# A change to a kernel

A Trainium2 kernel in raw Bass. Each change is traced through the code before it is run; then its result is given, and at the end why.

## The inputs

From the reference program:

~~~python
D_MODEL = 2048
BATCH = 1
SEQ = 256
DEPTH = 1
HEAD_DIM = 128
A_HEADS = 12
DILATED_PATTERNS = ((128, 1), (512, 4), (2048, 16))
B_HEADS = 8
M_HEADS = 4
M_HEAD_DIM = 256
MEM_LEN = 256
A_WIDTH = A_HEADS * HEAD_DIM
B_WIDTH = B_HEADS * HEAD_DIM
M_WIDTH = M_HEADS * M_HEAD_DIM
N_BRANCH = 3
BLK = 128
REL_BUCKETS = 32
REL_MAX_DIST = 2048
EPS = 1e-6
IN_WIDTHS = (A_WIDTH, A_WIDTH, A_WIDTH, A_WIDTH,
             B_WIDTH, B_WIDTH, B_WIDTH, B_WIDTH, B_HEADS,
             M_WIDTH, M_WIDTH, N_BRANCH * D_MODEL)
IN_COLS = 4 * A_WIDTH + 4 * B_WIDTH + B_HEADS + 2 * M_WIDTH + N_BRANCH * D_MODEL
kernel_name = "hybrid_gated_dilated_fox_memory_block"
_drawn_inputs = setup_inputs
def setup_inputs(seed: int = 0) -> dict:
    key = jax.random.key(seed)
    ks = jax.random.split(key, 20)
    f32 = jnp.float32
    def gain(k, shape):
        return 1.0 + 0.02 * jax.random.normal(k, shape, f32)
    return {
        "x": jax.random.normal(ks[0], (BATCH, SEQ, D_MODEL), f32),
        "mem": jax.random.normal(ks[1], (BATCH, MEM_LEN, D_MODEL), f32),
        "norm_g": gain(ks[2], (DEPTH, D_MODEL)),
        "mem_norm_g": gain(ks[3], (DEPTH, D_MODEL)),
        "w_in": jax.random.normal(ks[4], (DEPTH, D_MODEL, IN_COLS), f32) * D_MODEL ** -0.5,
        "b_forget": jnp.linspace(2.0, 6.0, B_HEADS, dtype=f32)[None]
                    + 0.1 * jax.random.normal(ks[5], (DEPTH, B_HEADS), f32),
        "b_gate": 0.02 * jax.random.normal(ks[6], (DEPTH, N_BRANCH, D_MODEL), f32),
        "rel_bias": 0.1 * jax.random.normal(ks[7], (REL_BUCKETS, A_HEADS), f32),
        "q_norm_a": gain(ks[8], (DEPTH, HEAD_DIM)),
        "k_norm_a": gain(ks[9], (DEPTH, HEAD_DIM)),
        "q_norm_b": gain(ks[10], (DEPTH, HEAD_DIM)),
        "k_norm_b": gain(ks[11], (DEPTH, HEAD_DIM)),
        "q_norm_m": gain(ks[12], (DEPTH, M_HEAD_DIM)),
        "k_norm_m": gain(ks[13], (DEPTH, M_HEAD_DIM)),
        "w_mem_kv": jax.random.normal(ks[14], (DEPTH, D_MODEL, 2 * M_WIDTH), f32) * D_MODEL ** -0.5,
        "w_proj_a": jax.random.normal(ks[15], (DEPTH, A_WIDTH, D_MODEL), f32) * A_WIDTH ** -0.5,
        "w_proj_b": jax.random.normal(ks[16], (DEPTH, B_WIDTH, D_MODEL), f32) * B_WIDTH ** -0.5,
        "w_proj_m": jax.random.normal(ks[17], (DEPTH, M_WIDTH, D_MODEL), f32) * M_WIDTH ** -0.5,
        "w_out": jax.random.normal(ks[18], (DEPTH, D_MODEL, D_MODEL), f32) * D_MODEL ** -0.5,
    }
def setup_inputs(seed=0):
    import zlib
    import numpy as np
    out = dict(_drawn_inputs(seed))
    spreads = {}
    factors = {'norm_g': 8.0,
     'mem_norm_g': 8.0,
     'b_gate': 8.0,
     'rel_bias': 8.0,
     'q_norm_a': 8.0,
     'k_norm_a': 8.0,
     'q_norm_b': 8.0,
     'k_norm_b': 8.0,
     'q_norm_m': 8.0,
     'k_norm_m': 8.0}
    for name, (base, spread) in spreads.items():
        noise = np.random.default_rng([zlib.crc32(name.encode()), seed]).standard_normal(out[name].shape)
        drawn = base * np.exp(spread * noise) if base else spread * noise
        out[name] = __import__('jax').numpy.asarray(drawn.astype(out[name].dtype))
    for name, factor in factors.items():
        out[name] = (out[name] * factor).astype(out[name].dtype)
    return out
~~~

## The kernel

This version passes the check below. Parts that the changes do not touch are left out, as marked.

~~~python
import math
import numpy as np
import concourse.bass as bass
from concourse import mybir
from concourse.alu_op_type import AluOpType as ALU
F32 = mybir.dt.float32
F32R = mybir.dt.float32r
ACT = mybir.ActivationFunctionType
AX = mybir.AxisListType
P = 128
D = 2048
S = 256
TT = S // P
KT = D // P
CW = 512
A_HEADS, B_HEADS, M_HEADS, HD, MD = 12, 8, 4, 128, 256
# ... lines 17 to 20 left out
M0 = F0 + B_HEADS
G0 = M0 + 2 * MW
NCOLS = G0 + 3 * D
EPS = 1e-6
MASKED = 1e30
LK = 4
UK = 2
RING = 4
CU = KT // UK
# ... lines 30 to 35 left out
AB_GROUPS = A_GROUPS + B_GROUPS
GROUPS = M_GROUPS + AB_GROUPS
NCH = D // CW
OZ_M, OZ_A, OZ_B = 0, PROJ_K[0], PROJ_K[0] + PROJ_K[1]
SEG = 3 * P
# ... lines 41 to 49 left out
U_OZ = (17, 18)
U_SQ = (10, 18)
U_NORM = (13, 21)
U_EVAC = (18, 26)
U_SPLIT = (23, 24)
# ... lines 55 to 60 stand in the diff
    def sb(name, shape, dt=F32):
        return nc.alloc_sbuf_tensor(name, shape, dt)
    hT = [sb("hT_hi", [P, KT, S], F32R), sb("hT_lo", [P, KT, S], F32R)]
    mT = [sb("mT_hi", [P, KT, S], F32R), sb("mT_lo", [P, KT, S], F32R)]
    ozT = [sb("ozT_hi", [P, sum(PROJ_K), S], F32R), sb("ozT_lo", [P, sum(PROJ_K), S], F32R)]
    raw = sb("w_raw", [P, RING, LK, CW])
    whi = sb("w_hi", [P, RING, UK, CW], F32R)
    wlo = sb("w_lo", [P, RING, UK, CW], F32R)
    group = sb("group", [P, 8 * 1024])
    def part(at, n):
        return group[:, at:at + n]
    qT = part(0, 1024).rearrange("p (b s) -> p b s", b=4)
    kT = part(1024, 1024).rearrange("p (b s) -> p b s", b=4)
    v_sb = part(2048, 1024).rearrange("p (t c) -> p t c", t=TT)
    silz = part(3072, 1024).rearrange("p (t c) -> p t c", t=TT)
    qn = part(4096, 1024).rearrange("p (t c) -> p t c", t=TT)
# ... lines 77 to 85 stand in the diff
    res = [part(0, 1024), part(1024, 1024), part(5120, 1024), part(5120 + 4 * SEG, 1024)]
    res = [r.rearrange("p (t c) -> p t c", t=TT) for r in res]
    cst = sb("cst", [P, P + S + S])
    ident = cst[:, 0:P]
    tri = cst[:, P:P + S]
    causal = cst[:, P + S:P + 2 * S]
    oh = sb("oh", [33, SEG])
    rel = sb("rel", [33, A_HEADS])
    dvec = oh[0:A_HEADS, :]
    gains = sb("gains", [P, 8])
    gq = sb("gq", [P, AB_GROUPS + 2])
    gk = sb("gk", [P, AB_GROUPS + 2])
    gcur = sb("gcur", [P, 2])
    wf = sb("wf", [P, KT, B_HEADS])
    wf_hi, wf_lo = (o[:, 0, 0:KT * B_HEADS].rearrange("p (k h) -> p k h", k=KT) for o in ozT)
    bf = sb("bf", [P, B_HEADS])
    ls = [sb(f"ls{i}", [P, TT, B_HEADS]) for i in range(8)]
# ... lines 103 to 108 stand in the diff
    hrx = sb("hrx", [P, TT])
    ss = sb("ss", [P, 8])
    ms = sb("ms", [P, 8])
    rs = sb("rs", [P, 8])
    rmin = sb("rmin", [P, 8])
    den = sb("den", [P, 8])
    inv = sb("inv", [P, 8])
    spare = sb("spare", [P, 2])
    rden = sb("rden", [P, 8])
    rel_dram = nc.dram_tensor("rel_by_distance", (A_HEADS, SEG), F32, kind="Internal").ap()
    bias_dram = nc.dram_tensor("bias_tiles", (AB_GROUPS, P, 4, SEG), F32, kind="Internal").ap()
    acc = [[nc.alloc_psum_tensor(f"acc{c}{t}", [P, CW], F32) for t in range(TT)] for c in range(2)]
    side = [nc.alloc_psum_tensor(f"side{i}", [P, CW], F32) for i in range(4)]
    x_banks = side + acc[1] + side[0:2]
# ... lines 123 to 129 stand in the diff
    chunk_taken = sem("chunk_taken")
    scores_done, logits_done, probs_done = sem("scores_done"), sem("logits_done"), sem("probs_done")
    probT_done, probT_copied, pv_done = sem("probT_done"), sem("probT_copied"), sem("pv_done")
    inv_done, rden_done, oz_done = sem("inv_done"), sem("rden_done"), sem("oz_done")
    ozT_done, oz_hi, oz_lo = sem("ozT_done"), sem("oz_hi"), sem("oz_lo")
    squares, sums, means, roots = sem("squares"), sem("sums"), sem("means"), sem("roots")
    qkT_done, qkT_evac = sem("qkT_done"), sem("qkT_evac")
    z_tanh, gains_set = sem("z_tanh"), sem("gains_set")
    bias_in, bias_out = sem("bias_in"), sem("bias_out")
    gb_in, gate_tanh = sem("gb_in"), sem("gate_tanh")
    mixed, mergedT_done, m_hi, m_lo = sem("mixed"), sem("mergedT_done"), sem("m_hi"), sem("m_lo")
# ... lines 141 to 148 stand in the diff
    mem_v = mem.rearrange("b (t p) d -> (b t) p d", p=P)
    out_v = out.rearrange("b (t p) d -> (b p) t d", p=P)
    x_c = x.rearrange("b (t p) d -> (b p) t d", p=P)
    w_in_v = w_in.rearrange("l (p k) n -> (l p) k n", k=KT)
    w_kv_v = w_mem_kv.rearrange("l (p k) n -> (l p) k n", k=KT)
# ... lines 154 to 165 left out
    with block as block:
        @block.sync
        def _(sp):
            sp.dma_start(ident, consts[:, 0:P]).then_inc(ident_in, 16)
            for t in range(TT):
                sp.dma_start(raw[:, 2 + t].rearrange("p k c -> p (k c)"), x_v[t]).then_inc(x_in[t], 16)
            def load(view, col, k, slot):
                sp.dma_start(raw[:, slot], view[:, k:k + LK, bass.ds(col, CW)]).then_inc(load_in[slot], 16)
            def loads(chunks, u0, before):
                i = 0
                for view, col, tiles in chunks:
                    for k in range(0, tiles, LK):
                        slot = i % RING
                        if i >= RING:
                            sp.wait_ge(lo_done, at(u0, 2 * (i - RING) + 2))
                        elif before is not None:
                            sp.wait_ge(lo_done, at(u0, 2 * (last_use(slot, before) - before) + 2))
                        elif slot >= 2:
# ... lines 184 to 194 stand in the diff
                loads([(w, c, KT) for w, c in body_chunks(kind, b)], u0, before)
            for b in range(M_GROUPS):
                body("m", b, b * BODY_U, None if b == 0 else 2 * CU)
            ab0 = M_GROUPS * BODY_U
            body("a", 0, ab0, 2 * CU)
            with sp.Fori(1, A_GROUPS) as b:
                body("a", b, ab0 + b * BODY_U, 2 * CU)
            with sp.Fori(A_GROUPS, AB_GROUPS) as b:
                body("b", b, ab0 + b * BODY_U, 2 * CU)
            def merge(n, first, u0, before):
                c = (n - first) * CW
                views = [(w_in_v[:, :, G0 + i * D:], KT) for i in (2, 0, 1)]
                views += [(w_pm, PROJ_K[0]), (w_pa, PROJ_K[1]), (w_pb, PROJ_K[2])]
                loads([(w[:, :, first * CW:], c, tiles) for w, tiles in views], u0, before)
            m0 = GROUPS * BODY_U
            merge(0, 0, m0, 2 * CU)
            with sp.Fori(1, NCH) as n:
                merge(n, 1, m0 + n * MERGE_U, MERGE_U // 2)
            loads([(w_o, n * CW, KT) for n in range(NCH)], m0 + NCH * MERGE_U, MERGE_U // 2)
        @block.gpsimd
        def _(pool):
            pool.memset(half[:], -0.5).then_inc(pre["half"], 1)
# ... lines 217 to 228 stand in the diff
            pool.wait_ge(pre["rootx"], 1)
            pool.tensor_tensor(rsx[:, 2:4], msx[:, 2:4], half[:, 0:2], ALU.pow).then_inc(pre["rootm"], 1)
            for i in range(2 * M_GROUPS):
                pool.wait_ge(means, i + 1)
                pool.tensor_tensor(rs[:, 0:4], ms[:, 0:4], half[:, 0:4], ALU.pow).then_inc(roots, 1)
            with pool.Fori(2 * M_GROUPS, 2 * GROUPS) as i:
                pool.wait_ge(means, i + 1)
                pool.tensor_tensor(rs[:], ms[:], half[:], ALU.pow).then_inc(roots, 1)
        @block.scalar
        def _(act):
            def hi(u0, s, lc, before=BODY_U):
                ld = s // 2
                slot = ld % RING
                act.wait_ge(load_in[slot], at(16 * lc[slot], 16 * (ld // RING + 1)))
                if s >= RING:
                    act.wait_ge(unit_used, at(u0, s - RING + 1))
                elif not (isinstance(u0, int) and u0 == 0):
                    act.wait_ge(unit_used, at(u0, last_use(s, before) - before + 1))
# ... lines 247 to 252 stand in the diff
                    col = i if w == 1 else 4 + 2 * (i - 4)
                    act.dma_start(gains[:, col:col + w], g.rearrange("l (h p) -> p (l h)", p=P))\
                       .then_inc(small_in, 16)
# ... lines 256 to 265 stand in the diff
                    k = 2 * j + i
# ... lines 267 to 311 stand in the diff
                act.wait_ge(unit_used, CU * c + CU)
# ... lines 313 to 319 stand in the diff
                r = t + (TT if kind == "m" and w else 0)
                act.activation(qn[:, t], acc[w][t][:], ACT.Square, scale=rsx[:, r:r + 1]).then_inc(squares, 1)
# ... lines 322 to 328 stand in the diff
                act.activation(silz[:, t], acc[1][t][:], ACT.Tanh, scale=hrx[:, t:t + 1]).then_inc(z_tanh, 1)
            def evac(kind, norm, which, bank, g):
                dst = (qT, kT)[which]
# ... lines 332 to 337 stand in the diff
                    for i in range(2):
                        o = act.activation(dst[:, 2 * bank + i], ps[:, i * S:(i + 1) * S], ACT.Copy,
                                           scale=(gq, gk)[which][:, AB_GROUPS + i:AB_GROUPS + i + 1])
                else:
                    act.wait_ge(gains_set, at(g, 1 - M_GROUPS))
                    o = act.activation(dst[:, 2 * bank:2 * bank + 2], ps[:], ACT.Copy,
                                       scale=gcur[:, which:which + 1])
                o.then_inc(qkT_evac, 1)
            def exps(kind, a, step):
                act.wait_ge(logits_done, at(2 * a, step + 1))
                if kind == "m":
                    if a > 0:
                        act.wait_ge(pv_done, 2 * a)
                    for t in range(TT):
                        i = 2 * step + t
                        o = act.activation(probs_m[:, step, t], side[step][:, t * S:(t + 1) * S], ACT.Exp,
                                           bias=rmin[:, i:i + 1], scale=-1.0, accum_out=den[:, i:i + 1])
                else:
                    for h in (2 * step, 2 * step + 1):
                        for i, c0, n in ((2 * h, 0, 2 * P), (2 * h + 1, 2 * P, P)):
                            o = act.activation(probs[:, h, c0:c0 + n], probs[:, h, c0:c0 + n], ACT.Exp,
                                               bias=rmin[:, i:i + 1], scale=-1.0, accum_out=den[:, i:i + 1])
                o.then_inc(probs_done, 1)
            def split_oz(k0, a, bank):
                act.wait_ge(ozT_done, at(2 * a, bank + 1))
                act.wait_ge(pre["fb"], 1)
                act.activation(ozT[0][:, bass.ds(k0 + 2 * bank, 2)], side[bank][:], ACT.Copy).then_inc(oz_hi, 1)
            def attention(kind, a, k0, s):
                if s in U_PROBS:
                    exps(kind, a, U_PROBS.index(s))
                if s in U_SPLIT:
                    split_oz(k0, a, U_SPLIT.index(s))
            def body(kind, g, b, lc, attn):
# ... lines 371 to 381 stand in the diff
                    else:
                        if s in U_Z:
                            z_post(attn[1], U_Z.index(s))
                        attention(*attn, s)
# ... lines 386 to 391 left out
                    if attn is not None and kind == "ab" and s == 11:
                        if not (isinstance(b, int) and b == 0):
# ... lines 394 to 409 left out
            def merged_split(n, bank):
                act.wait_ge(mergedT_done, at(2 * n, bank + 1))
                act.wait_ge(unit_used, M_GROUPS * BODY_U)
                act.activation(mT[0][:, bass.ds(4 * n + 2 * bank, 2)], side[bank][:], ACT.Copy).then_inc(m_hi, 1)
            def merge(n, attn):
                lc = [base[s] + n * merge_l[s] for s in range(RING)]
                for s in range(MERGE_U):
                    hi(m0 + n * MERGE_U, s, lc, BODY_U if attn else MERGE_U)
# ... lines 418 to 423 left out
                    if s == 7:
# ... lines 425 to 429 left out
                        else:
                            act.wait_ge(chunk_taken, 2 * (4 * GROUPS + 6 * n))
                            for i, src in enumerate((2, 0, 1)):
                                act.dma_start(gate_b[:, i], b_gate[0, src:src + 1, bass.ds(n * CW, CW)]
                                              .to_broadcast([P, CW])).then_inc(gb_in, 16)
                    for i in range(3):
                        for t in range(TT):
                            if s == 8 * i + 11 + t:
                                act.wait_ge(chunk_taken, at(2 * (4 * GROUPS + 6 * n), 2 * i + t + 1))
                                act.activation(gates[i][:, t], gates[i][:, t], ACT.Tanh, scale=0.5)\
# ... lines 440 to 461 left out
        def _(dve):
            def lo(u0, s):
                dve.wait_ge(hi_done, at(u0, s + 1))
                dve.tensor_tensor(wlo[:, s % RING], raw[:, (s // 2) % RING, UK * (s % 2):UK * (s % 2) + UK],
                                  whi[:, s % RING].bitcast(F32), ALU.subtract).then_inc(lo_done, 1)
# ... lines 467 to 472 stand in the diff
                    k = 2 * j + i
                    o = dve.scalar_tensor_tensor(hT[1][:, k], x_banks[j][:, i * S:(i + 1) * S], gx[:, k:k + 1],
                                                 hT[0][:, k].bitcast(F32), ALU.mult, ALU.subtract)
                o.then_inc(pre["x_lo"], 1)
            def norm_sums(g, norm, kind):
                heads, dim = (4, HD) if kind == "ab" else (2, MD)
                dve.wait_ge(squares, at(2 * norm, 2))
                dve.reduce_sum(ss[:, 0:2 * heads], qn.rearrange("p t (h d) -> p (t h) d", d=dim), AX.X)\
                   .then_inc(sums, 1)
                dve.wait_ge(sums, at(norm, 1))
                dve.tensor_scalar(ms[:, 0:2 * heads], ss[:, 0:2 * heads], 1.0 / dim, EPS, ALU.mult, ALU.add)\
                   .then_inc(means, 1)
# ... lines 485 to 490 stand in the diff
                                         acc[w][t][:].rearrange("p (h d) -> p h d", d=dim), rsx[:, x:x + 1], r,
                                         ALU.mult, ALU.mult).then_inc(chunk_taken, 1)
            def silu(g, t):
                dve.wait_ge(z_tanh, at(2 * g, t + 1))
                dve.scalar_tensor_tensor(silz[:, t], silz[:, t], 1.0, acc[1][t][:], ALU.add, ALU.mult)\
                   .then_inc(chunk_taken, 1)
            def logits(kind, a, step):
                dve.wait_ge(scores_done, at(2 * a, step + 1))
                if kind == "m":
                    dve.tensor_reduce(rmin[:, 2 * step:2 * step + 2], side[step][:].rearrange("p (t c) -> p t c", t=TT),
# ... lines 501 to 504 left out
                dve.wait_ge(pre["crow"], 2)
                dve.memset(spare[:, step:step + 1], 0.0)
                for h in (2 * step, 2 * step + 1):
                    for i, c0, n in ((2 * h, 0, 2 * P), (2 * h + 1, 2 * P, P)):
                        o = dve.tensor_tensor_reduce(out=probs[:, h, c0:c0 + n], in0=side[h][:, c0:c0 + n],
                                                     in1=bias[:, h, c0:c0 + n], scale=1.0, scalar=3e38,
                                                     op0=ALU.add, op1=ALU.min, accum_out=rmin[:, i:i + 1])
                o.then_inc(logits_done, 1)
            def copy_probT(kind, a, step):
                dve.wait_ge(probT_done, at(2 * a, step + 1))
                if kind == "m":
                    o = dve.tensor_copy(probs_m[:, step].rearrange("p t c -> p (t c)"), side[step][:])
                else:
                    for h in (2 * step, 2 * step + 1):
                        o = dve.tensor_copy(probs[:, h], side[h][:, 0:SEG])
# ... lines 520 to 546 left out
            def split_oz(k0, a, bank):
                dve.wait_ge(oz_hi, at(2 * a, bank + 1))
                dve.tensor_tensor(ozT[1][:, bass.ds(k0 + 2 * bank, 2)], side[bank][:].rearrange("p (k s) -> p k s", k=2),
                                  ozT[0][:, bass.ds(k0 + 2 * bank, 2)].bitcast(F32), ALU.subtract).then_inc(oz_lo, 1)
            def attention(kind, a, k0, s):
                if s in U_LOGITS:
                    logits(kind, a, U_LOGITS.index(s))
                if s in U_COPY:
                    copy_probT(kind, a, U_COPY.index(s))
                if s == U_COPY[1] + 1:
                    half_inverse(kind, a)
                if s in U_OZ:
                    gate_output(kind, a, U_OZ.index(s))
                if s in U_SPLIT:
                    split_oz(k0, a, U_SPLIT.index(s))
            def forget_bias(i):
                for h in range(4):
                    hh = 4 * i + h
                    ps = side[h // 2]
                    c0 = (h % 2) * S
                    dve.scalar_tensor_tensor(bias[:, h, 0:2 * P], ps[:, c0:c0 + 2 * P], ccol[:, 1, hh:hh + 1],
                                             causal[:, 0:2 * P], ALU.subtract, ALU.add)
                    o = dve.scalar_tensor_tensor(bias[:, h, 2 * P:], ps[:, c0:c0 + P], ccol[:, 0, hh:hh + 1],
                                                 causal[:, P:], ALU.subtract, ALU.add)
                o.then_inc(pre["fbias"], 1)
            def forget_rows(i):
                for h in range(4):
                    hh = 4 * i + h
                    dve.tensor_scalar(probs[:, h, 0:2 * P], tri, ls[7][:, 0, hh:hh + 1], None, ALU.mult)
                    o = dve.tensor_scalar(probs[:, h, 2 * P:], tri[:, 0:P], ls[7][:, 1, hh:hh + 1], None, ALU.mult)
                o.then_inc(pre["wtri"], 1)
            def beside_first(s):
                if s == 4:
                    dve.wait_ge(pre["sumx"], TT)
                    dve.tensor_scalar(msx[:, 0:2], ssx[:, 0:2], 1.0 / D, EPS, ALU.mult, ALU.add)\
                       .then_inc(pre["meanx"], 1)
                    dve.wait_ge(small_in, 16 * 9)
                    for i in range(AB_GROUPS):
                        c = 0 if i < A_GROUPS else 2
                        dve.tensor_scalar(gq[:, i:i + 1], gains[:, c:c + 1], -HD ** -0.5, None, ALU.mult)
# ... lines 587 to 624 stand in the diff
                    chain("c2", 3, dve.reciprocal(ls[6][:], ls[4][:]))
                    chain("c2", 4, dve.tensor_tensor(ls[1][:], ls[2][:], ls[6][:], ALU.mult))
                    chain("c2", 5, dve.tensor_tensor(ls[2][:], ls[1][:], ls[5][:], ALU.add))
# ... lines 628 to 656 stand in the diff
                        dve.wait_ge(pre["gains"], 1)
                        dve.tensor_copy(gcur[:, 0:1], gq[:, bass.ds(b, 1)])
                        dve.tensor_copy(gcur[:, 1:2], gk[:, bass.ds(b, 1)]).then_inc(gains_set, 1)
                    if attn is None:
                        beside_first(s)
                    else:
                        for t in range(TT):
                            if s == U_Z[t] + 1:
                                silu(attn[1], t)
                        attention(*attn, s)
# ... lines 667 to 670 left out
                            if s == U_NORM[w] + t:
                                normalise(kind, 2 * g + w, w, t)
                    if s in U_V:
                        t = U_V.index(s)
# ... lines 675 to 680 stand in the diff
            body("m", 0, None)
            body("m", 1, ("m", 0, OZ_M))
            body("ab", 2, ("m", 1, OZ_M + 4), 0)
            with dve.Fori(1, AB_GROUPS) as b:
# ... lines 685 to 687 left out
            def mix_last(n, t, c):
# ... lines 689 to 691 left out
                dve.scalar_tensor_tensor(product[:, t], gates[2][:, t], 1.0, acc[1][t][:], ALU.add, ALU.mult)\
                   .then_inc(chunk_taken, 1)
                dve.wait_ge(chunk_taken, at(2 * c, t + 1))
                dve.tensor_tensor(merged[:, t], merged[:, t], product[:, t], ALU.add).then_inc(mixed, 1)
            def merged_split(n, bank):
                dve.wait_ge(m_hi, at(2 * n, bank + 1))
                dve.tensor_tensor(mT[1][:, bass.ds(4 * n + 2 * bank, 2)], side[bank][:].rearrange("p (k s) -> p k s", k=2),
                                  mT[0][:, bass.ds(4 * n + 2 * bank, 2)].bitcast(F32), ALU.subtract).then_inc(m_lo, 1)
            def merge(n, attn):
                u0, c = m0 + n * MERGE_U, c0 + 6 * n
                for s in range(MERGE_U):
                    lo(u0, s)
                    if attn:
                        for t in range(TT):
                            if s == U_Z[t] + 1:
                                silu(attn[1], t)
                        attention(*attn, s)
# ... lines 709 to 723 left out
                    if s in (30, 31):
# ... lines 725 to 731 left out
                        dve.scalar_tensor_tensor(merged[:, t], gates[0][:, t], 1.0, acc[1][t][:],
                                                 ALU.add, ALU.mult).then_inc(chunk_taken, 1)
                    if s in (36, 37):
# ... lines 735 to 737 left out
                        dve.scalar_tensor_tensor(product[:, t], gates[1][:, t], 1.0, acc[0][t][:],
                                                 ALU.add, ALU.mult).then_inc(chunk_taken, 1)
                        dve.wait_ge(chunk_taken, at(2 * c, 9 + t))
                        dve.tensor_tensor(merged[:, t], merged[:, t], product[:, t], ALU.add).then_inc(mixed, 1)
# ... lines 742 to 762 left out
        def _(pe):
            def unit(u0, s, x_pair, k, banks, first, last):
                pe.wait_ge(lo_done, at(u0, s + 1))
                for j in range(UK):
                    for t in range(TT):
                        tok = slice(t * P, (t + 1) * P)
# ... lines 769 to 782 left out
            def scores(kind, a, step):
                pe.wait_ge(qkT_evac, at(4 * a, 4))
                if isinstance(a, int) and a == 0:
                    pe.wait_ge(pre["fbias"], 2)
# ... lines 787 to 810 left out
            def pv(kind, a, step):
# ... lines 812 to 819 left out
                else:
                    for j in range(2):
                        h = 2 * step + j
                        cols = slice(h * HD, (h + 1) * HD)
                        pe.matmul(bank[:, j * S + P:(j + 1) * S], probs[:, h, 0:P], v_sb[:, 0, cols],
                                  start=True, stop=False)
                        pe.matmul(bank[:, j * S + P:(j + 1) * S], probs[:, h, P:2 * P], v_sb[:, 1, cols],
                                  start=False, stop=True)
                        o = pe.matmul(bank[:, j * S:j * S + P], probs[:, h, 2 * P:], v_sb[:, 0, cols],
                                      start=True, stop=True)
                o.then_inc(pv_done, 1)
            def attention(kind, a, k0, s):
# ... lines 832 to 839 left out
                if s == S_OZT:
                    pe.wait_ge(oz_done, at(2 * a, 2))
                    transposes(side[0:2], silz, ozT_done)
            def tokens_T(t, js):
                xk = raw[:, 2 + t].rearrange("p q c -> p (q c)").rearrange("p (i k) -> p k i", k=KT)
                for j in js:
                    if j >= 6 and t == 0:
                        pe.wait_ge(pre["x_lo"], j - 5)
                    for i in range(2):
                        c0 = i * S + t * P
                        o = pe.transpose(x_banks[j][:, c0:c0 + P], xk[:, 2 * j + i], ident)
# ... lines 851 to 853 left out
            for t in range(TT):
                pe.wait_ge(x_in[t], 16)
                tokens_T(t, range(6))
            def beside_first(s):
# ... lines 858 to 866 stand in the diff
                        for t in range(TT):
                            mk = mem_sb[:, t].rearrange("p (i k) -> p k i", k=KT)
                            c0 = (k % 2) * S + t * P
# ... lines 870 to 903 stand in the diff
                        o = pe.matmul(side[h // 2][:, c0 + P:c0 + S], tri[:, P:S], probs[:, h, S:SEG],
                                      start=False, stop=True)
                    o.then_inc(pre["crow"], 1)
            def body(kind, g, attn):
                u0 = g * BODY_U
                for s in range(BODY_U):
                    w = s // CU
                    if attn is None:
                        beside_first(s)
                    else:
                        attention(*attn, s)
                    for i in range(2):
                        if s == (S_QT, S_KT)[i]:
                            pe.wait_ge(chunk_taken, at(8 * g, 2 * i + 2))
                            if attn is not None:
                                pe.wait_ge(probT_copied, at(2 * g, 0))
                            if i or attn is not None:
                                pe.wait_ge(qkT_evac, at(4 * g, 2 * i))
                            transposes(side[2:4], qn, qkT_done)
                    if s % CU == 0 and (attn is not None or w >= 2):
                        chunk_free(4 * g + w)
                    if attn is None and s < CU:
                        pe.wait_ge(pre["x_lo"], s + 1)
                    x_pair = hT
                    if kind == "m" and w in (1, 2):
                        x_pair = mT
                        if attn is None and s == CU:
                            pe.wait_ge(pre["mT_lo"], 4)
                        if attn is None and s == CU + CU // 2:
                            pe.wait_ge(pre["mT_lo"], 8)
# ... lines 934 to 1006 left out
~~~

## The check

Each version is built for the chip and then run in the instruction-level simulator with its race detector on. The run must end, and the outputs must be finite and agree with the reference within bounds. A version can fail by a data race, a semaphore race, a deadlock, NaN or inf, wrong values, a read of memory that it has not written, or a refusal by the build. The simulator fills memory that was never written with NaN and refuses most reads of bytes that still belong to an earlier tile. The race detector takes semaphore waits and drains, with what follows from them, as order. Queue order serves between TensorE's matmuls and transposes, except in the row-tile case below; on another engine it does not order a compute instruction's write after an earlier compute instruction's read, whatever the distance. It also counts as data races, when nothing orders them, two engines on one PSUM bank and 32-partition quadrant, reads included; two matmuls from different row tiles of one tiling mode into one bank and quadrant; and two Pool instructions in which different Q7 cores both read or both write the same 16 partitions, the cores being counted from each operand's start partition. A wait on an engine's compute instruction covers its earlier compute instructions. Most reads of SBUF or PSUM bytes last written under another tensor's name are refused, padding included.

## Change 1, to the kernel above

~~~diff
--- before.py
+++ after.py
@@ -55,6 +55,8 @@
 U_V = (27, 28)
 def last_use(slot, n):
     return max(x for x in range(n) if x % RING == slot)
+def x_evac(s):
+    return {0: (0,), 1: (1, 2), 2: (3, 4), 3: (5, 6), 4: (7,)}.get(s, ())
 def hybrid_block(nc, x, mem, norm_g, mem_norm_g, w_in, b_forget, b_gate, rel_bias,
                  q_norm_a, k_norm_a, q_norm_b, k_norm_b, q_norm_m, k_norm_m,
                  w_mem_kv, w_proj_a, w_proj_b, w_proj_m, w_out, consts, onehot, out):
@@ -77,9 +79,9 @@
     probs = part(5120, 4 * SEG).rearrange("p (h c) -> p h c", h=4)
     probs_m = part(5120, 1024).rearrange("p (h t c) -> p h t c", h=2, t=TT)
     bias = part(5120 + 4 * SEG, 4 * SEG).rearrange("p (h c) -> p h c", h=4)
-    waste = [part(0, D), part(D, D)]
-    gm_row = part(D, D)
-    mem_sb = part(4096, 4096).rearrange("p (t c) -> p t c", t=TT)
+    mem_sb = part(0, 2 * D).rearrange("p (t c) -> p t c", t=TT)
+    waste = part(3 * D, D)
+    fbT = part(5120, S)[0:B_HEADS]
     gates = [part(1024 * i, 1024).rearrange("p (t c) -> p t c", t=TT) for i in range(3)]
     merged, product = silz, qn
     gate_b = part(5120 + 4 * SEG, 3 * CW).rearrange("p (i c) -> p i c", i=3)
@@ -103,6 +105,7 @@
     ccol = sb("ccol", [P, TT, B_HEADS])
     half = sb("half", [P, 8])
     gx = sb("gx", [P, KT])
+    gm = sb("gm", [P, KT])
     ssx = sb("ssx", [P, 4])
     msx = sb("msx", [P, 4])
     rsx = sb("rsx", [P, 4])
@@ -123,7 +126,7 @@
     sem = nc.alloc_semaphore
     load_in = [sem(f"load_in{i}") for i in range(RING)]
     x_in = [sem(f"x_in{i}") for i in range(TT)]
-    gx_in, mem_in, gm_in = sem("gx_in"), sem("mem_in"), sem("gm_in")
+    gx_in, mem_in = sem("gx_in"), sem("mem_in")
     ident_in, cst_in = sem("ident_in"), sem("cst_in")
     small_in, wf_in = sem("small_in"), sem("wf_in")
     hi_done, lo_done, unit_used = sem("hi_done"), sem("lo_done"), sem("unit_used")
@@ -141,8 +144,8 @@
     res_in, out_sem = sem("res_in"), sem("out_sem")
     pre = {n: sem("pre_" + n) for n in (
         "half rel gains sumx meanx rootx halfx xT x_hi x_lo wf_hi wf_lo dvec dvec_sb dvec_out "
-        "summ meanm rootm mn mTp mT_hi mT_lo "
-        "fb v0 v1 vneg e u ln c1 c2 c3 c4 lf wtri ccol ccol_sb crow fbias").split()}
+        "summ meanm rootm mTp mT_hi mT_lo "
+        "fbT fbT_sb fb v0 v1 vneg e u ln c1 c2 c3 c4 lf wtri ccol ccol_sb crow fbias").split()}
     def at(n, k):
         return n + k
     x_v = x.rearrange("b (t p) d -> (b t) p d", p=P)
@@ -184,11 +187,9 @@
                             sp.wait_ge(pre["xT"], 8)
                             sp.wait_ge(pre["sumx"], slot - 1)
                         load(view, col, k, slot)
-                        if before is None and i == 1:
-                            for t in range(TT):
-                                sp.dma_start(mem_sb[:, t], mem_v[t]).then_inc(mem_in, 16)
-                            sp.wait_ge(pre["sumx"], 2)
-                            sp.dma_start(gm_row, mem_norm_g.to_broadcast([P, D])).then_inc(gm_in, 16)
+                        if before is None and i in (1, 3):
+                            sp.dma_start(mem_sb[:, i // 2], mem_v[i // 2]).then_inc(mem_in, 16)
+                        if before is None and i == 3:
                             sp.dma_start(cst[:, P:], consts[:, P:]).then_inc(cst_in, 16)
                         i += 1
             def body(kind, b, u0, before):
@@ -217,12 +218,6 @@
             pool.wait_ge(pre["half"], 1)
             pool.memset(rel[32:33, :], 1.0).then_inc(pre["rel"], 1)
             pool.wait_ge(pre["rel"], 1)
-            pool.wait_ge(gm_in, 16)
-            pool.wait_ge(mem_in, 16 * TT)
-            for t in range(TT):
-                pool.wait_ge(pre["summ"], t + 1)
-                pool.tensor_tensor(mem_sb[:, t], mem_sb[:, t], gm_row, ALU.mult).then_inc(pre["mn"], 1)
-                pool.wait_ge(pre["mn"], t + 1)
             pool.wait_ge(pre["meanx"], 1)
             pool.tensor_tensor(rsx[:, 0:2], msx[:, 0:2], half[:, 0:2], ALU.pow).then_inc(pre["rootx"], 1)
             pool.wait_ge(pre["meanm"], 1)
@@ -247,6 +242,7 @@
                 act.activation(whi[:, s % RING], raw[:, slot, UK * (s % 2):UK * (s % 2) + UK], ACT.Copy)\
                    .then_inc(hi_done, 1)
             act.dma_start(gx[:], norm_g.rearrange("l (p k) -> (l p) k", k=KT)).then_inc(gx_in, 16)
+            act.dma_start(gm[:], mem_norm_g.rearrange("l (p k) -> (l p) k", k=KT)).then_inc(gx_in, 16)
             with nc.allow_non_contiguous_dma(reason="vectors of a few hundred words, once"):
                 for i, (g, w) in enumerate(((q_norm_a, 1), (k_norm_a, 1), (q_norm_b, 1), (k_norm_b, 1),
                                             (q_norm_m, 2), (k_norm_m, 2))):
@@ -256,10 +252,8 @@
             act.dma_start(rel[0:32, :], rel_bias).then_inc(small_in, 16)
             act.dma_start(oh[:], onehot).then_inc(small_in, 16)
             act.dma_start(bf[:], b_forget.to_broadcast([P, B_HEADS])).then_inc(small_in, 16)
-            for t in range(TT):
-                act.wait_ge(x_in[t], 16)
-                act.activation(waste[t], raw[:, 2 + t].rearrange("p k c -> p (k c)"), ACT.Square,
-                               accum_out=ssx[:, t:t + 1]).then_inc(pre["sumx"], 1)
+            act.wait_ge(gx_in, 32)
+            act.activation(spare[:, 0:1], gx[:, 0:1], ACT.Tanh)
             def tokens_hi(j):
                 act.wait_ge(pre["xT"], j + 1)
                 for i in range(2):
@@ -267,45 +261,47 @@
                     o = act.activation(hT[0][:, k], x_banks[j][:, i * S:(i + 1) * S], ACT.Copy, scale=gx[:, k:k + 1])
                 o.then_inc(pre["x_hi"], 1)
             def beside_first(s):
-                if s in (3, 4):
-                    t = s - 3
-                    act.wait_ge(mem_in, 16 * TT)
+                if s in (12, 13):
+                    t = s - 12
                     if t:
                         act.wait_ge(pre["summ"], t)
-                    act.activation(waste[0], mem_sb[:, t], ACT.Square, accum_out=ssx[:, 2 + t:3 + t])\
+                    act.activation(waste, mem_sb[:, t], ACT.Square, accum_out=ssx[:, 2 + t:3 + t])\
                        .then_inc(pre["summ"], 1)
                 if s == 1:
                     with nc.allow_non_contiguous_dma(reason="eight columns, once"):
                         act.dma_start(wf[:], w_in_v[:, :, F0:F0 + B_HEADS]).then_inc(wf_in, 16)
                 for r in range(2):
                     for j in range(4):
-                        if s == 5 + 3 * r + j // 2:
+                        if s == 7 + 3 * r + j // 2:
                             act.wait_ge(pre["mTp"], 4 * r + j + 1)
-                            act.activation(mT[0][:, 8 * r + 2 * j:8 * r + 2 * j + 2], side[j][:],
-                                           ACT.Copy).then_inc(pre["mT_hi"], 1)
+                            for i in range(2):
+                                k = 8 * r + 2 * j + i
+                                o = act.activation(mT[0][:, k], side[j][:, i * S:(i + 1) * S], ACT.Copy,
+                                                   scale=gm[:, k:k + 1])
+                            o.then_inc(pre["mT_hi"], 1)
                 if s == 9:
                     act.wait_ge(wf_in, 16)
                     act.activation(wf_hi, wf[:], ACT.Copy).then_inc(pre["wf_hi"], 1)
-                if s == 12:
+                if s == 17:
                     act.wait_ge(pre["vneg"], 1)
                     act.activation(ls[3][:], ls[2][:], ACT.Exp).then_inc(pre["e"], 1)
-                if s == 13:
+                if s == 15:
                     act.wait_ge(pre["dvec"], 1)
-                    act.activation(dvec, side[1][0:A_HEADS, 0:SEG], ACT.Copy).then_inc(pre["dvec_sb"], 1)
+                    act.activation(dvec, side[2][0:A_HEADS, 0:SEG], ACT.Copy).then_inc(pre["dvec_sb"], 1)
                     act.wait_ge(pre["dvec_sb"], 1)
                     act.dma_start(rel_dram, dvec).then_inc(pre["dvec_out"], 16)
-                if s == 14:
+                if s == 19:
                     act.wait_ge(pre["u"], 1)
                     act.activation(ls[5][:], ls[4][:], ACT.Ln).then_inc(pre["ln"], 1)
-                if s == 16:
+                if s == 18:
                     act.wait_ge(pre["dvec_out"], 16)
                     for g in range(A_GROUPS):
                         for c0, n, d0 in ((0, 2 * P, 0), (P, P, 2 * P)):
                             src = bass.AP(rel_dram.tensor, g * 4 * SEG + P - 1 + c0, [[SEG, 4], [-1, P], [1, n]])
                             act.dma_start(bias_dram[g, :, :, d0:d0 + n].rearrange("p h c -> h p c"), src)\
                                .then_inc(bias_out, 16)
-                if s in (24, 29):
-                    i = (24, 29).index(s)
+                if s in (27, 31):
+                    i = (27, 31).index(s)
                     act.wait_ge(pre["fbias"], i + 1)
                     act.dma_start(bias_dram[A_GROUPS + i], bias).then_inc(bias_out, 16)
             def square(kind, w, c, norm, t):
@@ -313,7 +309,6 @@
                 if isinstance(norm, int) and norm == 1:
                     act.wait_ge(pre["rootm"], 1)
                 if isinstance(norm, int) and norm == 0:
-                    act.wait_ge(pre["mTp"], 8)
                     act.wait_ge(pre["rootx"], 1)
                 else:
                     act.wait_ge(qkT_done, at(2 * norm, 0))
@@ -322,7 +317,6 @@
             def z_post(g, t):
                 act.wait_ge(unit_used, BODY_U * g + BODY_U)
                 if isinstance(g, int) and g == 0:
-                    act.wait_ge(pre["mn"], 2)
                     act.wait_ge(pre["halfx"], 1)
                 else:
                     act.wait_ge(ozT_done, at(2 * g, 0))
@@ -332,6 +326,8 @@
                 act.wait_ge(qkT_done, at(2 * norm, bank + 1))
                 if not (isinstance(g, int) and g == 0):
                     act.wait_ge(scores_done, at(2 * g, 0))
+                else:
+                    act.wait_ge(pre["mTp"], 8)
                 act.wait_ge(pre["gains"], 1)
                 ps = side[2 + bank]
                 if kind == "m":
@@ -371,11 +367,8 @@
                 u0 = g * BODY_U
                 for s in range(BODY_U):
                     if attn is None:
-                        if s == 0:
-                            act.wait_ge(gx_in, 16)
-                        if s < 4:
-                            tokens_hi(2 * s)
-                            tokens_hi(2 * s + 1)
+                        for j in x_evac(s):
+                            tokens_hi(j)
                     hi(u0, s, lc)
                     if attn is None:
                         beside_first(s)
@@ -467,6 +460,14 @@
             def chain(name, n, ins):
                 ins.then_inc(pre[name], 1)
                 dve.wait_ge(pre[name], n)
+            for t in range(TT):
+                dve.wait_ge(x_in[t], 16)
+                if t:
+                    dve.wait_ge(pre["sumx"], t)
+                xr = raw[:, 2 + t].rearrange("p k c -> p (k c)")
+                dve.tensor_tensor_reduce(out=waste, in0=xr, in1=xr, scale=1.0, scalar=0.0, op0=ALU.mult,
+                                         op1=ALU.add, accum_out=ssx[:, t:t + 1]).then_inc(pre["sumx"], 1)
+            dve.wait_ge(gx_in, 32)
             def tokens_lo(j):
                 dve.wait_ge(pre["x_hi"], j + 1)
                 for i in range(2):
@@ -485,6 +486,8 @@
             def normalise(kind, norm, w, t):
                 heads, dim = (4, HD) if kind == "ab" else (2, MD)
                 dve.wait_ge(roots, at(norm, 1))
+                if isinstance(norm, int) and norm == 1:
+                    dve.wait_ge(pre["rootm"], 1)
                 r = rs[:, t * heads:(t + 1) * heads].rearrange("p (h o) -> p h o", o=1).to_broadcast([P, heads, dim])
                 x = t + (TT if kind == "m" and w else 0)
                 dve.scalar_tensor_tensor(qn[:, t].rearrange("p (h d) -> p h d", d=dim),
@@ -587,38 +590,41 @@
                         dve.tensor_copy(gk[:, i:i + 1], gains[:, c + 1:c + 2])
                     dve.tensor_scalar(gq[:, AB_GROUPS:], gains[:, 4:6], -MD ** -0.5, None, ALU.mult)
                     dve.tensor_copy(gk[:, AB_GROUPS:], gains[:, 6:8]).then_inc(pre["gains"], 1)
-                if s == 7:
+                if s == 14:
                     dve.wait_ge(pre["summ"], TT)
                     dve.tensor_scalar(msx[:, 2:4], ssx[:, 2:4], 1.0 / D, EPS, ALU.mult, ALU.add)\
                        .then_inc(pre["meanm"], 1)
+                if s == 8:
                     dve.wait_ge(pre["rootx"], 1)
                     dve.tensor_scalar(hrx[:], rsx[:, 0:2], 0.5, None, ALU.mult).then_inc(pre["halfx"], 1)
                 if s == 9:
                     dve.wait_ge(pre["wf_hi"], 1)
                     dve.tensor_tensor(wf_lo, wf[:], wf_hi.bitcast(F32), ALU.subtract).then_inc(pre["wf_lo"], 1)
-                if s == 10:
-                    dve.wait_ge(pre["halfx"], 1)
-                    dve.wait_ge(pre["rootm"], 1)
                 for r in range(2):
                     for j in range(4):
-                        if s == 5 + 3 * r + j // 2:
+                        if s == 7 + 3 * r + j // 2:
                             dve.wait_ge(pre["mT_hi"], 4 * r + j + 1)
-                            dve.tensor_tensor(mT[1][:, 8 * r + 2 * j:8 * r + 2 * j + 2],
-                                              side[j][:].rearrange("p (k s) -> p k s", k=2),
-                                              mT[0][:, 8 * r + 2 * j:8 * r + 2 * j + 2].bitcast(F32),
-                                              ALU.subtract).then_inc(pre["mT_lo"], 1)
-                if s == 11:
+                            for i in range(2):
+                                k = 8 * r + 2 * j + i
+                                o = dve.scalar_tensor_tensor(mT[1][:, k], side[j][:, i * S:(i + 1) * S],
+                                                             gm[:, k:k + 1], mT[0][:, k].bitcast(F32),
+                                                             ALU.mult, ALU.subtract)
+                            o.then_inc(pre["mT_lo"], 1)
+                if s == 14:
+                    dve.wait_ge(pre["fbT"], 1)
+                    dve.tensor_copy(fbT, side[0][0:B_HEADS, 0:S]).then_inc(pre["fbT_sb"], 1)
+                if s == 16:
                     dve.wait_ge(pre["fb"], 1)
                     for t in range(TT):
-                        o = dve.scalar_tensor_tensor(ls[0][:, t], side[0][:, t * B_HEADS:(t + 1) * B_HEADS],
+                        o = dve.scalar_tensor_tensor(ls[0][:, t], side[1][:, t * B_HEADS:(t + 1) * B_HEADS],
                                                      rsx[:, t:t + 1], bf[:], ALU.mult, ALU.add)
                     chain("v0", 1, o)
                     chain("v1", 1, dve.tensor_scalar(ls[1][:], ls[0][:], -1.0, None, ALU.mult))
                     dve.tensor_tensor(ls[2][:], ls[0][:], ls[1][:], ALU.min).then_inc(pre["vneg"], 1)
-                if s == 13:
+                if s == 18:
                     dve.wait_ge(pre["e"], 1)
                     dve.tensor_scalar(ls[4][:], ls[3][:], 1.0, None, ALU.add).then_inc(pre["u"], 1)
-                if s == 15:
+                if s == 20:
                     dve.wait_ge(pre["ln"], 1)
                     chain("c2", 1, dve.tensor_scalar(ls[1][:], ls[4][:], -1.0, None, ALU.add))
                     chain("c2", 2, dve.tensor_tensor(ls[2][:], ls[3][:], ls[1][:], ALU.subtract))
@@ -628,29 +634,30 @@
                     chain("c2", 6, dve.tensor_scalar(ls[6][:], ls[0][:], 0.0, None, ALU.min))
                     chain("c2", 7, dve.tensor_tensor(ls[7][:], ls[6][:], ls[2][:], ALU.subtract))
                     dve.tensor_copy(ls[3][:], ls[7][:]).then_inc(pre["lf"], 1)
-                if s == 16:
+                    dve.wait_ge(pre["lf"], 1)
                     dve.wait_ge(cst_in, 16)
+                    dve.wait_ge(pre["summ"], TT)
                     forget_rows(0)
-                if s == 19:
+                if s == 23:
                     dve.wait_ge(pre["ccol"], 1)
                     dve.tensor_copy(ccol[:].rearrange("p t h -> p (t h)"), side[0][:, 0:TT * B_HEADS])\
                        .then_inc(pre["ccol_sb"], 1)
-                if s == 23:
+                if s == 26:
                     dve.wait_ge(pre["crow"], 1)
                     dve.wait_ge(pre["ccol_sb"], 1)
                     forget_bias(0)
-                if s == 24:
+                if s == 27:
                     forget_rows(1)
-                if s == 28:
+                if s == 31:
                     dve.wait_ge(pre["crow"], 2)
                     dve.wait_ge(bias_out, 16 * (2 * A_GROUPS + 1))
                     forget_bias(1)
             def body(kind, g, attn, b=None):
                 u0 = g * BODY_U
                 for s in range(BODY_U):
-                    if attn is None and s < 4:
-                        tokens_lo(2 * s)
-                        tokens_lo(2 * s + 1)
+                    if attn is None:
+                        for j in x_evac(s):
+                            tokens_lo(j)
                     lo(u0, s)
                     if s == 9 and kind == "ab":
                         dve.wait_ge(qkT_evac, at(4 * g, 0))
@@ -675,6 +682,8 @@
                         dve.wait_ge(unit_used, at(u0, 3 * CU))
                         if attn is not None:
                             dve.wait_ge(pv_done, at(2 * g, 0))
+                        else:
+                            dve.wait_ge(pre["summ"], TT)
                         r = t + (TT if kind == "m" else 0)
                         dve.tensor_scalar(v_sb[:, t], acc[0][t][:], rsx[:, r:r + 1], None, ALU.mult)\
                            .then_inc(chunk_taken, 1)
@@ -858,9 +867,9 @@
                 if s == 1:
                     for t in range(TT):
                         tokens_T(t, range(6, 8))
-                if s in (4, 7):
-                    r = (4, 7).index(s)
-                    pe.wait_ge(pre["mn"], 2)
+                if s in (6, 9):
+                    r = (6, 9).index(s)
+                    pe.wait_ge(mem_in, 16 * TT)
                     pe.wait_ge(*((pre["mT_lo"], 4) if r else (pre["x_lo"], 8)))
                     for k in range(8 * r, 8 * r + 8):
                         bank = side[(k % 8) // 2]
@@ -870,34 +879,38 @@
                             o = pe.transpose(bank[:, c0:c0 + P], mk[:, k], ident)
                         if k % 2:
                             o.then_inc(pre["mTp"], 1)
-                if s == 10:
+                if s == 12:
                     pe.wait_ge(pre["mT_lo"], 8)
                     pe.wait_ge(pre["wf_lo"], 1)
-                    for t in range(TT):
-                        tok = slice(t * P, (t + 1) * P)
-                        dst = side[0][:, t * B_HEADS:(t + 1) * B_HEADS]
-                        for k in range(KT):
-                            pe.matmul(dst, hT[0][:, k, tok], wf_hi[:, k], start=k == 0, stop=False)
-                            pe.matmul(dst, hT[0][:, k, tok], wf_lo[:, k], start=False, stop=False)
-                            o = pe.matmul(dst, hT[1][:, k, tok], wf_hi[:, k], start=False, stop=k == KT - 1)
-                    o.then_inc(pre["fb"], 1)
-                if s == 11:
+                    for k in range(KT):
+                        dst = side[0][0:B_HEADS, 0:S]
+                        pe.matmul(dst, wf_hi[:, k], hT[0][:, k], start=k == 0, stop=False)
+                        pe.matmul(dst, wf_hi[:, k], hT[1][:, k], start=False, stop=False)
+                        o = pe.matmul(dst, wf_lo[:, k], hT[0][:, k], start=False, stop=k == KT - 1)
+                    o.then_inc(pre["fbT"], 1)
+                if s == 13:
                     pe.wait_ge(small_in, 16 * 9)
                     pe.wait_ge(pre["rel"], 1)
-                    pe.matmul(side[1][0:A_HEADS, 0:SEG], rel[:], oh[:], start=True, stop=True)\
+                    pe.matmul(side[2][0:A_HEADS, 0:SEG], rel[:], oh[:], start=True, stop=True)\
                       .then_inc(pre["dvec"], 1)
-                if s == 18:
+                if s == 15:
+                    pe.wait_ge(pre["fbT_sb"], 1)
+                    for t in range(TT):
+                        o = pe.transpose(side[1][:, t * B_HEADS:(t + 1) * B_HEADS], fbT[:, t * P:(t + 1) * P],
+                                         ident[0:B_HEADS, 0:B_HEADS])
+                    o.then_inc(pre["fb"], 1)
+                    pe.wait_ge(pre["dvec_sb"], 1)
+                if s == 22:
                     pe.wait_ge(cst_in, 16)
                     pe.wait_ge(pre["lf"], 1)
                     pe.matmul(side[0][:, 0:B_HEADS], tri[:, 0:P], ls[7][:, 0], start=True, stop=True)
                     pe.matmul(side[0][:, B_HEADS:2 * B_HEADS], tri[:, P:S], ls[7][:, 0], start=True, stop=False)
                     pe.matmul(side[0][:, B_HEADS:2 * B_HEADS], tri[:, 0:P], ls[7][:, 1], start=False, stop=True)\
                       .then_inc(pre["ccol"], 1)
-                if s in (20, 26):
-                    i = (20, 26).index(s)
+                if s in (24, 29):
+                    i = (24, 29).index(s)
                     pe.wait_ge(pre["wtri"], i + 1)
                     pe.wait_ge(*((pre["ccol_sb"], 1) if i == 0 else (pre["fbias"], 1)))
-                    pe.wait_ge(pre["dvec_sb"], 1)
                     for h in range(4):
                         c0 = (h % 2) * S
                         pe.matmul(side[h // 2][:, c0:c0 + S], tri[:, P:S], probs[:, h, 0:S], start=True, stop=False)
~~~

### Trace

1. Hunks in the diff's order.
- New `x_evac(s)`: a schedule of the eight token pairs over steps 0 to 4.
- Views of `group`: `mem_sb` moves to words 0..4095, `waste` becomes one 2048-word view at 6144..8191, and `fbT` is new at 5120..5375 on partitions 0..7. `gm_row` goes.
- New `gm` [P, 16]. Semaphores `gm_in`, `pre["mn"]` go; `fbT`, `fbT_sb` come.
- SP: `mem_sb` halves load at i = 1 and 3; the gain-row DMA goes.
- Pool: the multiply by `gm_row` goes, with its `gm_in`, `mem_in`, `summ` waits.
- ACT: `gm` loads on `gx_in` (waits now 32), a Tanh writes `spare`, x squares leave ACT, mem squares move to steps 12 and 13, mT evacuations move to 7, 8, 10, 11 with scale `gm`, and the gate chain is respaced. `square` loses `mTp`, `z_post` loses `mn`, `evac` gains `mTp`.
- DVE: x sums by `tensor_tensor_reduce`, `meanm` moves from step 7 to 14, a `rootm` wait joins `normalise` for norm 1, a copy to `fbT` is added, later steps move, `v_sb` waits `summ`.
- PE: mem transposes at 6 and 9, forget logits transposed into `side[0]` then back into `side[1]`, `dvec` into `side[2]`.

2. Start-up. DVE waits `x_in[t]`, reads `raw[:, 2 + t]` as [P, 2048], writes `waste` of the same shape, and increments `sumx`; t = 1 first waits `sumx` 1, so the write over `waste` is ordered. The initial `scalar=0.0` suits an add. SP reloads slot 2 at `sumx` 1 and slot 3 at `sumx` 2, both after `xT` 8. Those two waits cover the new DVE readers and the PE readers.

3. Could `x_evac` block the first units? Step 0 evacuates j = 0, step 1 gives 1 and 2, step 2 gives 3 and 4, step 3 gives 5 and 6, step 4 gives 7. PE unit s wants `x_lo` s + 1: unit 0 wants 1 and unit 4 wants 5, which DVE has by its step 2. PE at step 1 needs `x_lo` 1 and 2 before tokens 6 and 7; both come from DVE steps 0 and 1, whose `tokens_lo` precedes `lo`. Slot 2 is first needed by ACT unit 4 and waits on `xT` 8, which PE delivers at step 1. No circle here.

4. `gx_in` has two DMAs of 16 and only waits of 32, so every increment is needed before either waiter passes. The added Tanh reads `gx` after that wait. Its write to `spare[:, 0:1]` precedes ACT's `x_hi` increments, which DVE waits on long before its memset of `spare`.

5. Mem path. PE at step 6 waits `mem_in` 32 and `x_lo` 8, so the side banks have been read out. ACT steps 7 and 8 take `mTp` 1..4 and DVE the matching `mT_hi`; `mT_lo` 4 arrives at DVE step 8. PE unit 8 wants `mT_lo` 4, while `hi(8)` wants only `unit_used` 5, so progress continues. The second half at PE step 9 gives `mT_lo` 8 at DVE step 11, before PE unit 12 asks for it.

6. ACT squares mem at steps 12 and 13 with no `mem_in` wait of its own. Its earlier `mTp` waits imply that PE passed `mem_in`. The same chain runs through `x_lo` 8, later in DVE's queue than both `sumx` instructions, so ACT's write over `waste` follows DVE's. `summ` 2 appears after ACT's `hi(13)`, which needs `unit_used` 10.

7. Who consumes `summ`? The only producer of `meanm` is now in DVE's
`if s == 14:` with `dve.wait_ge(pre["summ"], TT)`, then `.then_inc(pre["meanm"], 1)`. Pool's remaining order is: wait `meanx` 1, write `rsx[:, 0:2]`, then `pool.wait_ge(pre["meanm"], 1)`, wait `rootx`, write `rsx[:, 2:4]` with `rootm`, and only then `for i in range(2 * M_GROUPS): pool.wait_ge(means, i + 1)` with `.then_inc(roots, 1)`. So no `roots` increment exists before DVE step 14 has issued `meanm`.

8. Does DVE need `roots` before its step 14? `U_NORM = (13, 21)` is unchanged, and the body calls `normalise(kind, 2 * g + w, w, t)` under `if s == U_NORM[w] + t`. For the first body, g = 0, w = 0, t = 0, this fires at s = 13. Its first line is `dve.wait_ge(roots, at(norm, 1))`, with norm = 0, so `roots` >= 1. DVE's body is a plain ascending loop over s, so `beside_first(14)` is issued after this wait.

9. Could another increment release it? `roots` is incremented in the printed kernel only by Pool's two loops. `meanm` is incremented only at DVE step 14. Before the change it was issued at step 7, six steps ahead of the wait. Now DVE at 13 waits for Pool's `roots` 1, and Pool waits for DVE's `meanm` at 14. Pool's queue is in program order, and the Trainium skill's PSUM page describes the vector and Pool queues as strict FIFO, so neither later instruction overtakes the wait. Lines 667 to 670 are partly left out, but the printed condition and call suffice.

10. The remaining places, briefly. The new forget product has lhsT [128, 8] and rhs [128, 256], giving [8, 256] in one bank, one group opened at k = 0. The back transposes turn [8, 128] into [128, 8] with an 8 by 8 identity, in `side[1]`, which was drained by `mT_lo` 8. `forget_rows(0)` overwrites `fbT` after DVE's `fb` wait at step 16. `evac` over `mem_sb` would be ordered by `mTp` 8, and against ACT's own squares through `chunk_taken` 2, since DVE's second normalise follows its `summ` wait. These orders look sound, but execution never gets to most of them.

11. Weighing: no refusal or race stands out before step 13, while the cycle of steps 7 to 9 holds on every schedule. The forecast is a hang, with DVE at `roots` 1, Pool at `meanm` 1, and the other engines running dry behind DVE's missing `lo_done`.

Verdict before the run: it deadlocks (chance of passing: 3 in 100).

### Result

The version deadlocked.

~~~text
DeadlockException: Deadlock detected!
simulate(): machine quiescent with 46 timeline(s) still parked — deadlock:
  core 0 I-2171: parked on SemWait { wait: SyncWait { sync_type: semaphore, id: 131, ant_name: Some("roots"), wait_mode: sem_ge_imm, wait_value: Some(1), wait_reg: None }, receive_overhead_ns: 7 }
  core 0 I-3683: parked on SemWait { wait: SyncWait { sync_type: semaphore, id: 113, ant_name: Some("lo_done"), wait_mode: sem_ge_imm, wait_value: Some(15), wait_reg: None }, receive_overhead_ns: 29 }
[cut]
~~~

## Trying a fix

Steps 7 to 9 found this fault: I-2171, parked on `roots` 1, is DVE's `normalise` at step 13; I-3683, parked on `lo_done` 15, fits PE unit 14, starved behind it. With Pool's order as it stands, `meanm` must precede that wait; step 13's earlier `beside_first` call supplies it.

~~~diff
--- before.py
+++ after.py
@@ -591,5 +591,5 @@
                     dve.tensor_scalar(gq[:, AB_GROUPS:], gains[:, 4:6], -MD ** -0.5, None, ALU.mult)
                     dve.tensor_copy(gk[:, AB_GROUPS:], gains[:, 6:8]).then_inc(pre["gains"], 1)
-                if s == 14:
+                if s == 13:
                     dve.wait_ge(pre["summ"], TT)
                     dve.tensor_scalar(msx[:, 2:4], ssx[:, 2:4], 1.0 / D, EPS, ALU.mult, ALU.add)\
~~~

DVE calls `beside_first(13)` before `normalise`, so Pool can finish `rootm` and reach its `roots` loop. The new wait for `summ` 2 needs ACT's step 13, whose `hi` wants only `unit_used` 10, while DVE has already issued `lo(13)`; no new circle appears. The order of `summ` before `chunk_taken` 2 stays. The respaced gate chain, mostly not reached before, could hide a second fault, in left-out lines above all. Chance of passing: 85 in 100.

The patched version passed the check.

The run confirms that `meanm` ahead of the first `roots` wait breaks the cycle; it was not run on a chip. The patch cures the fault and leaves the change's other lines in place. DVE waits for both mem sums before its first `normalise`, as it did before the change. By the printed lines step 12 could hold the block too, since ACT's `hi(13)` needs only `unit_used` 10; no run tested that.

## Why change 1 failed

Each engine runs its own stream in order, and a wait blocks what stands behind it. This comes from the code and from the Trainium skill's PSUM page, which calls the vector and Pool queues strict FIFO. Before the change `meanm` was issued at step 7, six steps before the `roots` wait. By the same rule a chip should hang too; that is inferred and was not run.

The trace in hindsight. The forecast of a deadlock was right, and steps 7 to 9 decided it.

Step 8 calls the `roots` wait the first line of `normalise`; it is the first wait, after the line that sets `heads, dim`. Step 8 also leaned on the partly left-out lines around the call, and the reported `roots` wait for 1 supports it.

The patched version, which differs only in the step of the `meanm` block, also bears out step 10's remarks on soundness as far as the check goes; it says nothing of a chip.

To carry over. When a step that increments a semaphore is moved later on one engine, follow the engine that waits for it: list what that queue issues after the wait, and check that the first engine needs none of it, directly or through another engine, before the new place.
